# A change to a kernel

A Trainium2 kernel in raw Bass. Each change is traced through the code before it is run; then its result is given, and at the end why.

## The inputs

From the reference program:

~~~python
D_MODEL = 1024
BATCH = 1
SEQ = 256
DEPTH = 1
HEAD_DIM = 64
N_HEADS_MOBA = D_MODEL // HEAD_DIM // 2
N_HEADS_SWA = D_MODEL // HEAD_DIM // 2
N_KV_SWA = 2
N_HEADS = N_HEADS_MOBA + N_HEADS_SWA
D_MOBA = N_HEADS_MOBA * HEAD_DIM
D_SWA_Q = N_HEADS_SWA * HEAD_DIM
D_SWA_KV = N_KV_SWA * HEAD_DIM
D_MIX = D_MOBA + D_SWA_Q
D_IN = 3 * D_MOBA + D_SWA_Q + 2 * D_SWA_KV
MOBA_BLOCK = 256
MOBA_TOPK = 3
MOBA_QCHUNK = 32
SWA_WINDOW = 128
SWA_BLOCK = 128
REL_BUCKETS = 32
REL_MAX_DIST = 1024
N_EXPERTS = 32
TOP_K = 4
D_FF = 1024
SWIGLU_LIMIT = 7.0
SWIGLU_ALPHA = 1.702
EPS = 1e-5
NEG = -1e30
kernel_name = "hymba_moba_swa_sink_moe_adaln"
_drawn_inputs = setup_inputs
def setup_inputs(seed: int = 0) -> dict:
    key = jax.random.key(seed)
    ks = jax.random.split(key, 20)
    f32 = jnp.float32
    def nrm(k, shape, s):
        return jax.random.normal(k, shape, f32) * s
    return {
        "x": nrm(ks[0], (BATCH, SEQ, D_MODEL), 1.0),
        "c": nrm(ks[1], (BATCH, D_MODEL), 1.0),
        "g_attn": 1.0 + nrm(ks[2], (DEPTH, D_MODEL), 0.02),
        "w_ada": nrm(ks[3], (DEPTH, D_MODEL, 6 * D_MODEL), 0.5 * D_MODEL ** -0.5),
        "b_ada": nrm(ks[4], (DEPTH, 6 * D_MODEL), 0.02),
        "w_in": nrm(ks[5], (DEPTH, D_MODEL, D_IN), D_MODEL ** -0.5),
        "b_in": nrm(ks[6], (DEPTH, D_IN), 0.02),
        "w_out": nrm(ks[7], (DEPTH, D_MIX, D_MODEL), D_MIX ** -0.5),
        "b_out": nrm(ks[8], (DEPTH, D_MODEL), 0.02),
        "rel_table": nrm(ks[9], (REL_BUCKETS, N_HEADS), 0.5),
        "sinks": nrm(ks[10], (DEPTH, N_HEADS_SWA), 1.0),
        "g_ffn": 1.0 + nrm(ks[11], (DEPTH, D_MODEL), 0.02),
        "w_router": nrm(ks[12], (DEPTH, D_MODEL, N_EXPERTS), D_MODEL ** -0.5),
        "b_router": nrm(ks[13], (DEPTH, N_EXPERTS), 0.01),
        "w_gate_up": nrm(ks[14], (DEPTH, N_EXPERTS, D_MODEL, 2 * D_FF), D_MODEL ** -0.5),
        "b_gate_up": nrm(ks[15], (DEPTH, N_EXPERTS, 2 * D_FF), 0.02),
        "w_down": nrm(ks[16], (DEPTH, N_EXPERTS, D_FF, D_MODEL), D_FF ** -0.5),
        "b_down": nrm(ks[17], (DEPTH, N_EXPERTS, D_MODEL), 0.02),
        "g_final": 1.0 + nrm(ks[18], (D_MODEL,), 0.02),
    }
def setup_inputs(seed=0):
    import zlib
    import numpy as np
    out = dict(_drawn_inputs(seed))
    spreads = {}
    factors = {'g_attn': 7.695,
     'b_in': 6.587,
     'b_out': 5.025,
     'sinks': 23.02,
     'g_ffn': 3.731,
     'b_router': 5.731,
     'b_gate_up': 8.0,
     'b_down': 42.863,
     'g_final': 8.498}
    for name, (base, spread) in spreads.items():
        noise = np.random.default_rng([zlib.crc32(name.encode()), seed]).standard_normal(out[name].shape)
        drawn = base * np.exp(spread * noise) if base else spread * noise
        out[name] = __import__('jax').numpy.asarray(drawn.astype(out[name].dtype))
    for name, factor in factors.items():
        out[name] = (out[name] * factor).astype(out[name].dtype)
    return out
~~~

## The kernel

This version passes the check below. Parts that the changes do not touch are left out, as marked.

~~~python
from contextlib import ExitStack
import math
import concourse.bass as bass
from concourse import mybir
import numpy as np
P = 128
D = 1024
S = 256
TT = S // P
KT = D // P
DH = 64
NH = 16
NHM = 8
D_IN = 2304
NE = 32
# ... lines 16 to 25 left out
SLOTS = 64
PB = 4
ROUNDS = S // SLOTS
RING = 8
HT = KT // 2
CW = 512
EPB = 4
CPE = 6
ITERS = NE // EPB
HB = 4
# ... lines 36 to 41 left out
SHIFT_A, SCALE_A, GATE_A, SHIFT_F, SCALE_F, GATE_F = range(6)
ADA = [("ada", part * D + half * CW) for part in (SCALE_A, SHIFT_A, GATE_A, SHIFT_F, SCALE_F, GATE_F) for half in (0, 1)]
# ... lines 44 to 47 left out
POOL_ADA = 7, 8, 9, 11
PRE = len(HEAD_CHUNKS)
# ... lines 50 to 65 left out
def mask_rows():
    rows = np.zeros((2, NH), np.float32)
# ... lines 68 to 70 left out
def build(nc, x, vectors, w_ada, b_ada_row, w_in, b_in_row, w_out, b_out, rel_table,
          sinks, w_router, b_router, w_gate_up, b_gate_up, w_down, b_down, g_final, bucket_hot, masks,
          toeplitz, out):
    with ExitStack() as ctx:
        def sb(name, shape, dt=F32):
            return ctx.enter_context(nc.sbuf_tensor(name, shape, dt))
        def sem(name):
            return ctx.enter_context(nc.semaphore(name))
        bank = [ctx.enter_context(nc.psum_tensor(f"bank{i}", [P, 512], F32)) for i in range(8)]
        ring = sb("ring", [P, RING, KT, CW])
        x_rows = sb("x_rows", [P, TT, D])
        xn_rows = sb("xn_rows", [P, TT, D])
        hT = sb("hT", [P, KT, S])
        gates = sb("gates", [P, 2, D])
        ident = sb("ident", [P, P])
        ones = sb("ones", [P, P])
        earlier = sb("earlier", [P, P])
        slot_no = sb("slot_no", [P, SLOTS])
        col = sb("col", [P, 160])
        VECS = 90
        c_sb, ga_sb, gf_sb = col[:, 0:8], col[:, 8:16], col[:, 16:24]
        ba_sb, bi_sb = col[:, 24:72], col[:, 72:90]
        sc_sb = col[:, 90:98]
        nbq_sb = col[:, 98:106]
        mul_a, add_a = col[:, 106:114], col[:, 114:122]
        mul_f, add_f = col[:, 122:130], col[:, 130:138]
        stat = sb("stat", [P, 16])
        eps = stat[:, 14:15]
        sink_sb = sb("sink_sb", [P, NHM])
        nsink_sb = sb("nsink_sb", [P, NHM])
        table_sb = sb("table_sb", [BUCKETS + 2, NH])
        wr_sb = sb("wr_sb", [P, KT, NE])
        br_sb = sb("br_sb", [P, NE])
# ... lines 104 to 114 left out
        bias = late[:, 0:4096].rearrange("p (h n) -> p h n", h=NH)
        qT = late[:, 4096:6144].rearrange("p (b n) -> p b n", b=8)
        kT = late[:, 6144:7424].rearrange("p (b n) -> p b n", b=5)
        v_rows = late[:, 7424:8704].rearrange("p (t n) -> p t n", t=TT)
# ... lines 119 to 125 left out
        y_rows = piece(2 * 512).rearrange("p (h n) -> p h n", h=2)
# ... lines 127 to 136 left out
        top8, chosen, combine = route[:, :, 76:84], route[:, :, 84:116], route[:, :, 116:148]
        top_stat = route[:, :, 148:152]
        bdown_sb = gates[0:NE, 0, :]
        gfin = gates[:, 0, :]
        bgu = hT[:, :, :].rearrange("p k n -> p (k n)")
        half_in = [[sem(f"half_in{i}_{hf}") for hf in range(2)] for i in range(RING)]
# ... lines 143 to 153 stand in the diff
        sc_sig, sc_ready = sem("sc_sig"), sem("sc_ready")
        xn_ready, x_turned, hT_dve, hT_act = sem("xn_ready"), sem("x_turned"), sem("hT_dve"), sem("hT_act")
        mod_ready, ada_rows, ada_taken = sem("mod_ready"), sem("ada_rows"), sem("ada_taken")
        proj, proj_act, proj_dve = sem("proj"), sem("proj_act"), sem("proj_dve")
        scores, lows, exps, probs_ready = sem("scores"), sem("lows"), sem("exps"), sem("probs_ready")
        p_turned, pT_ready, o_ready, o_taken = sem("p_turned"), sem("pT_ready"), sem("o_ready"), sem("o_taken")
        mixed, x1_ready, xn1_ready, x1_turned = sem("mixed"), sem("x1_ready"), sem("xn1_ready"), sem("x1_turned")
        h2_dve, h2_act, logits_ready, top_ready = sem("h2_dve"), sem("h2_act"), sem("logits_ready"), sem("top_ready")
        top_exp, chosen_ready, places = sem("top_exp"), sem("chosen_ready"), sem("places")
        comb_ready, comb_turned, combT_ready = sem("comb_ready"), sem("comb_turned"), sem("combT_ready")
        routed = sem("routed")
        bdown_in, bgu_in = sem("bdown_in"), sem("bgu_in")
        picks, gathered, xT_ready = sem("picks"), sem("gathered"), sem("xT_ready")
        gate_cut, is_ready = sem("gate_cut"), sem("is_ready")
        sig_ready, act_ready = sem("sig_ready"), sem("act_ready")
        dve_e = sem("dve_e")
        act_turned, actT_ready, y_ready = sem("act_turned"), sem("actT_ready"), sem("y_ready")
        g_turned, gT_ready, scattered = sem("g_turned"), sem("gT_ready"), sem("scattered")
        moe_done, x2_ready, fin_ready = sem("moe_done"), sem("x2_ready"), sem("fin_ready")
        block = ctx.enter_context(nc.Block())
        G, U, T, Y = bank[4], bank[5], bank[6], bank[7]
        def wait_half(eng, n, hf, it=None):
            landed = 16 * (n // RING + 1)
            eng.wait_ge(half_in[n % RING][hf], landed if it is None else it * (16 * EPB * CPE // RING) + landed)
        def wait_chunk(eng, n):
            for hf in range(2):
                wait_half(eng, n, hf)
        def chunk_no(kind):
            return HEAD_CHUNKS.index(kind)
        JOB_CHUNK = [chunk_no(kind) for kind in (Q_M, K_M, V_M, Q_S, KV_S)]
# ... lines 184 to 190 stand in the diff
        X1_ORDER = ((0, 0), (0, 1), (1, 0), (1, 1))
        X2_ORDER = ((0, 0), (1, 0), (0, 1), (1, 1))
        def job_signal(job):
            return (half_used, 2) if job % 2 else (proj, 1)
        def wait_job(eng, job):
            if job % 2:
                eng.wait_ge(half_used, 2 * (JOB_CHUNK[job // 2] + 1))
            else:
                eng.wait_ge(proj, job // 2 + 1)
        def wait_experts(eng, it, e, chunks):
            eng.wait_ge(half_used, it * (2 * EPB * CPE) + 2 * (PRE + CPE * e + chunks))
# ... lines 202 to 214 left out
        def _(sp):
            for t in range(TT):
                sp.dma_start(x_rows[:, t, :], x[t * P:(t + 1) * P, :]).then_inc(x_in, 16)
            sp.dma_start(col[:, 0:VECS], vectors).then_inc(vec_in, 16)
            source = {"ada": w_ada, "in": w_in, "out": w_out}
            for n, (kind, first) in enumerate(HEAD_CHUNKS):
                if n == 3:
                    sp.wait_ge(line_copied, 1)
                if (kind, first) == KV_S:
                    sp.wait_ge(line_out, 16)
                    sp.dma_start(bias[:, :, :], bass.AP(toeplitz.tensor, toeplitz.offset, [[1, P], [384, NH], [1, S]])
                                 ).then_inc(bias_in, 16)
                w = min(CW, source[kind].shape[1] - first)
                for hf in range(2):
                    if n >= RING:
                        sp.wait_ge(half_used, 2 * (n - RING) + hf + 1)
# ... lines 231 to 236 stand in the diff
                        n = PRE + CPE * e + j
                        for hf in range(2):
                            sp.wait_ge(half_used, it * (2 * EPB * CPE) + (2 * (n - RING) + hf + 1))
                            rows = slice(hf * HT * P, (hf + 1) * HT * P)
                            if j < 4:
                                src = w_gate_up[bass.ds(p * EPB + e, 1), rows, j * CW:(j + 1) * CW]
                            else:
                                src = w_down[bass.ds(p * EPB + e, 1), rows, (j - 4) * CW:(j - 3) * CW]
                            sp.dma_start(ring[:, n % RING, hf * HT:(hf + 1) * HT],
                                         src.rearrange("a (k p) n -> p (a k) n", p=P)
                                         ).then_inc(half_in[n % RING][hf], 16)
            all_rounds(sp, load_experts)
            for t in range(TT):
                sp.wait_ge(fin_ready, t + 1)
                sp.dma_start(out[t * P:(t + 1) * P, :], xn_rows[:, t, :]).then_inc(result_out, 16)
            sp.wait_ge(result_out, 16 * TT)
        @block.gpsimd
        def _(pool):
            pool_steps = [0]
            def pool_ada_chunk(i):
# ... lines 257 to 259 left out
                pool.tensor_tensor(w, w, sc_sb.unsqueeze(2).broadcast_to([P, KT, CW]), ALU.mult).then_inc(pool_sum, 1)
                for rows in (4, 2, 1):
                    pool_steps[0] += 1
                    pool.wait_ge(pool_sum, pool_steps[0])
                    pool.tensor_tensor(w[:, 0:rows], w[:, 0:rows], w[:, rows:2 * rows], ALU.add
                                       ).then_inc(pool_sum if rows > 1 else pool_rows, 1)
            pool.memset(eps, EPS).then_inc(consts, 1)
            pool.memset(ones[:, :], 1.0).then_inc(consts, 1)
            pool.wait_ge(consts, 2)
            pool.affine_select(out=ident[:, :], in_=ones[:, :], compare_op=ALU.is_equal, fill=0.0,
# ... lines 270 to 276 stand in the diff
            pool.wait_ge(b_out_in, 16)
            pool.wait_ge(ada_taken, 2)
            pool.tensor_tensor(xn_rows[:, 0, :], xn_rows[:, 0, :], gates[:, 0, :], ALU.mult).then_inc(b_out_gated, 1)
            pool.wait_ge(b_out_gated, 1)
            for t in range(TT):
                pool.tensor_tensor(x_rows[:, t, :], x_rows[:, t, :], xn_rows[:, 0, :], ALU.add
                                   ).then_inc(b_out_added, 1)
            pool.wait_ge(sc_ready, 1)
# ... lines 285 to 287 left out
            pool.memset(slot_of[:, :, ROUNDS * NE:], -1.0).then_inc(pads, 1)
            pool.memset(weight_of[:, :, ROUNDS * NE:], 0.0).then_inc(pads, 1)
            pool.wait_ge(o_ready, NH)
            pool.memset(logit[:, :, NE:NE + 4], BIG).then_inc(pads, 1)
# ... lines 292 to 307 stand in the diff
                             accum_out=stat[:, t:t + 1]).then_inc(squares, 1)
# ... lines 309 to 338 stand in the diff
                    b_sb = (nbq_sb if dst is qT else bi_sb)[:, bias_col + j:bias_col + j + 1]
                    to, frm = (ap.rearrange("p (t n) -> p t n", t=TT)
                               for ap in (dst[:, blk + j, :], job_bank[job][:, j * S:(j + 1) * S]))
                    if dst is qT:
                        frm = frm[:, :, ::-1]
                    last = a.activation(to, frm, ACT.Identity,
                                        bias=b_sb, scale=-DH ** -0.5 if dst is qT else 1.0)
                last.then_inc(proj_act, 1)
# ... lines 347 to 349 left out
            def exp_head(h):
                a.wait_ge(lows, h + 1)
                a.activation(prob[:, h % PB, 0:256], prob[:, h % PB, 0:256], ACT.Exp, bias=lowest[:, h, 1:2],
                             scale=-1.0, accum_out=rowsum[:, h, 1:2])
# ... lines 354 to 356 left out
                a.activation(prob[:, h % PB, 256:384], prob[:, h % PB, 256:384], ACT.Exp, bias=lowest[:, h, 0:1],
                             scale=-1.0, accum_out=rowsum[:, h, 0:1]).then_inc(exps, 1)
            def take_pT(h):
# ... lines 360 to 362 left out
                a.activation(probT[:, h % 2, :], bank[2 + h % 2][:, 0:384], ACT.Copy).then_inc(pT_ready, 1)
            a.wait_ge(wr_in, 16 * 3)
# ... lines 365 to 370 left out
                if h >= 2:
                    take_pT(h - 2)
            def rms_rows(ready, order, pieces, before):
                a.activation(stat[:, 15:16], eps, ACT.Sqrt)
# ... lines 375 to 381 stand in the diff
                    if half == 0:
                        a.activation(stat[:, 8 + t:9 + t], stat[:, 4 + 2 * t:5 + 2 * t], ACT.Identity, bias=eps,
                                     scale=1.0 / D).then_inc(first_half, 1)
                    else:
# ... lines 386 to 392 stand in the diff
                a.wait_ge(mod_f_ready, 1)
                for k in range(4, KT):
                    last = a.activation(hT[:, k, t * P:(t + 1) * P], turned[t][1][:, (k % 4) * P:(k % 4 + 1) * P],
                                        ACT.Identity, bias=add_f[:, k:k + 1], scale=mul_f[:, k:k + 1])
# ... lines 397 to 401 left out
            a.dma_start(bgu[0:NE, :], b_gate_up).then_inc(bgu_in, 16)
            a.wait_ge(comb_turned, 1)
            a.activation(combT, U[0:NE, 0:S], ACT.Copy).then_inc(combT_ready, 1)
            def experts(it, p):
                for e in range(EPB):
                    u, odd = divmod(e, 2)
                    a.wait_ge(gate_cut, it * EPB + (e + 1))
                    a.activation(sig, gate, ACT.Sigmoid, scale=ALPHA).then_inc(sig_ready, 1)
                    if not odd:
                        a.wait_ge(g_turned, it * 2 + (u + 1))
                        a.wait_ge(scattered, it * 2 + (u + 1))
                        a.activation(gT.rearrange("p t s n -> p (t s n)"), G[:, :], ACT.Copy).then_inc(gT_ready, 1)
# ... lines 414 to 426 stand in the diff
            def link(ins):
# ... lines 428 to 443 stand in the diff
                if i > 6:
                    v.wait_ge(p_turned, NH)
# ... lines 446 to 459 stand in the diff
            v.tensor_tensor(add_a, bank[4][:, 8:16], ba_sb[:, SHIFT_A * KT:(SHIFT_A + 1) * KT], ALU.add)
            v.scalar_tensor_tensor(mul_a, mul_a, 1.0, ga_sb, ALU.add, ALU.mult).then_inc(mod_ready, 1)
            v.wait_ge(mod_ready, 1)
# ... lines 463 to 472 stand in the diff
                v.tensor_tensor(g, gate_bank[i][:, :], g, ALU.add).then_inc(ada_taken, 1)
            def take_v(job):
                wait_job(v, job)
                if job == 9:
                    for t in range(TT):
                        last = v.tensor_tensor(v_rows[:, t, 512:640], job_bank[job][:, t * P:(t + 1) * P],
# ... lines 479 to 482 left out
                last.then_inc(proj_dve, 1)
            v.wait_ge(same_in, 16 * 6)
# ... lines 485 to 535 left out
            def residual(half, t):
                if t == 0:
                    v.wait_ge(mixed, half + 1)
                else:
                    v.wait_ge(half_used, 2 * (chunk_no(("out", half * CW)) + 1))
                cols = slice(half * CW, (half + 1) * CW)
                link(v.tensor_tensor(xn_rows[:, t, cols], mixer_bank[half][t][:, :], gates[:, 0, cols], ALU.mult))
                v.tensor_tensor(x_rows[:, t, cols], x_rows[:, t, cols], xn_rows[:, t, cols], ALU.add
                                ).then_inc(x1_ready, 1)
            def normalise_rows(t):
                v.wait_ge(roots, 2 + t)
# ... lines 547 to 551 left out
            ada_chunk(10)
            residual(1, 0)
            normalise_rows(0)
            residual(1, 1)
            v.wait_ge(half_used, 2 * (chunk_no(ADA[9]) + 1))
# ... lines 557 to 563 stand in the diff
                for k in range(4):
# ... lines 565 to 570 stand in the diff
                link(v.tensor_tensor(logit[:, t, 0:NE], bank[t][:, 0:NE], br_sb[:, :], ALU.add))
                link(v.max(top8[:, t, :], logit[:, t, 0:NE]))
                v.tensor_scalar(top_stat[:, t, 0:1], top8[:, t, 0:1], -1.0, None, ALU.mult).then_inc(top_ready, 1)
                link(v.memset(top8[:, t, TOPK:8], BIG))
                link(v.match_replace(left[:, t, :], top8[:, t, :], logit[:, t, 0:NE + 4], -BIG))
                v.tensor_tensor(chosen[:, t, :], left[:, t, 0:NE], logit[:, t, 0:NE], ALU.is_lt
                                ).then_inc(chosen_ready, 1)
            v.wait_ge(places, 1)
# ... lines 579 to 585 stand in the diff
                        last = v.tensor_scalar(pick[:, t, i * SLOTS:(i + 1) * SLOTS], slot_no[:, :],
                                               slot_of[:, t, bass.ds(first + i, 1)], None, ALU.is_equal)
                last.then_inc(picks, 1)
            def weigh_tokens(first):
                for t in range(TT):
# ... lines 591 to 605 left out
            def experts(it, p):
                for e in range(EPB):
                    u, odd = divmod(e, 2)
                    before = it * (2 * EPB) + 2 * e
# ... lines 610 to 612 left out
                    wait_experts(v, it, e, 2)
                    v.tensor_scalar(gate, G[:, :], LIMIT, None, ALU.min).then_inc(gate_cut, 1)
                    v.wait_ge(gate_cut, it * EPB + (e + 1))
                    v.wait_ge(sig_ready, it * EPB + (e + 1))
                    v.tensor_tensor(gate, gate, sig, ALU.mult).then_inc(dve_e, 1)
                    wait_experts(v, it, e, 4)
                    v.tensor_scalar(up, U[:, :], LIMIT, -LIMIT, ALU.min, ALU.max).then_inc(dve_e, 1)
                    v.wait_ge(dve_e, before + 2)
                    v.scalar_tensor_tensor(act, up, 1.0, gate, ALU.add, ALU.mult).then_inc(act_ready, 1)
                    if not odd:
# ... lines 623 to 628 stand in the diff
                link(v.tensor_tensor(combine[:, t, :], combine[:, t, :], chosen[:, t, :], ALU.mult))
                link(v.tensor_reduce(top_stat[:, t, 1:2], combine[:, t, :], AX.X, ALU.add))
                link(v.reciprocal(top_stat[:, t, 2:3], top_stat[:, t, 1:2]))
                v.tensor_scalar(combine[:, t, :], combine[:, t, :], top_stat[:, t, 2:3], None, ALU.mult
                                ).then_inc(comb_ready, 1)
            mark_expert(0, 0)
            v.wait_ge(comb_ready, TT)
            for r in range(ROUNDS):
# ... lines 637 to 642 stand in the diff
            last.then_inc(routed, 1)
            take_gate(11)
            take_xT(0, 0)
            v.wait_ge(routed, 1)
# ... lines 647 to 657 stand in the diff
                v.scalar_tensor_tensor(xn_rows[:, t, :], x_rows[:, t, :], stat[:, 12 + t:13 + t], gfin,
                                       ALU.mult, ALU.mult).then_inc(fin_ready, 1)
        @block.tensor
        def _(pe):
            pe.wait_ge(hot_in, 48)
            pe.matmul(bank[7][0:NH, 0:384], table_sb[:, :], hot_sb, start=True, stop=True).then_inc(line_ready, 1)
            pe.wait_ge(consts, 5)
            for t in range(TT):
                pe.wait_ge(xn_ready, t + 1)
                for half in range(2):
                    for j in range(4):
                        k = 4 * half + j
                        last = pe.transpose(bank[2 * t + half][:, j * P:(j + 1) * P], xn_rows[:, t, k * P:(k + 1) * P],
                                            ident[:, :])
                    last.then_inc(x_turned, 1)
# ... lines 673 to 694 stand in the diff
                return job
            def ada_total(i):
                if i in POOL_ADA:
                    acc = ring[:, chunk_no(ADA[i]) % RING, 0]
# ... lines 699 to 706 stand in the diff
                else:
# ... lines 708 to 720 stand in the diff
                    ada_total(ADA.index(kind))
                    n += 1
                    continue
                wait_chunk(pe, n)
                if kind in (Q_M, K_M, Q_S):
# ... lines 726 to 734 stand in the diff
                n += 1
            def score(h):
                if h >= 2:
                    pe.wait_ge(lows, h - 1)
                rows = slice(DH * (h % 2), DH * (h % 2) + DH)
# ... lines 740 to 840 left out
            for t in range(TT):
                pe.wait_ge(h2_dve, t + 1)
                for k in range(KT):
                    if k == 4:
                        pe.wait_ge(h2_act, t + 1)
                    last = pe.matmul(bank[t][:, 0:NE], hT[:, k, t * P:(t + 1) * P], wr_sb[:, k, :],
# ... lines 847 to 863 stand in the diff
                    if k % 4 == 3:
                        last.then_inc(gathered, 1)
            def scatter(stop):
                for t in range(TT):
# ... lines 868 to 875 stand in the diff
                odd = e % 2
                for c in range(2):
                    n = PRE + CPE * e + 2 * g + c
                    for k in range(KT):
                        if k % HT == 0:
                            wait_half(pe, n, k // HT, it)
# ... lines 882 to 905 left out
            def experts(it, p, opening=False):
                for e in range(EPB):
                    u, odd = divmod(e, 2)
                    first = PRE + CPE * e
                    pe.wait_ge(is_ready, it * EPB + (e + 1))
# ... lines 911 to 913 left out
                    if odd:
                        pe.wait_ge(picks, it * 2 + (u + 2))
                        gather(it * EPB + e)
                    products(e, it, 0, G, None if odd else half_of_xT + 2)
                    if not odd:
                        if opening and u == 1:
# ... lines 920 to 925 stand in the diff
                        for t in range(TT):
                            for s in range(2):
                                last = pe.transpose(G[:, (2 * t + s) * P:(2 * t + s + 1) * P],
                                                    put[:, t, s * SLOTS:s * SLOTS + P], ident[:, :])
# ... lines 930 to 933 left out
                    pe.wait_ge(act_ready, it * EPB + (e + 1))
# ... lines 935 to 939 left out
                    pe.wait_ge(actT_ready, it * EPB + (e + 1))
                    if odd:
                        pe.wait_ge(xT_ready, half_of_xT + 4)
                    for c in range(2):
                        n = first + 4 + c
                        for k in range(KT):
                            if k % HT == 0:
                                wait_half(pe, n, k // HT, it)
                            blk, part = 2 * (k // 4) + k % 2, k % 4 // 2
                            for half in range(2):
                                rows = half ^ odd
# ... lines 951 to 959 left out
            for t in range(TT):
                pe.transpose(U[0:NE, t * P:(t + 1) * P], combine[:, t, :], ident[:, :]
                             ).then_inc(comb_turned if t else scattered, 1)
            pe.wait_ge(bgu_in, 16)
# ... lines 964 to 969 stand in the diff
           w_gate_up, b_gate_up, w_down, b_down, g_final):
    import concourse.bacc as bacc
    from concourse.bass_utils import run_bass_kernel_spmd
    def columns(a, tiles):
# ... lines 974 to 1004 left out
~~~

## The check

Each version is built for the chip and then run in the instruction-level simulator with its race detector on. The run must end, and the outputs must be finite and agree with the reference within bounds. A version can fail by a data race, a semaphore race, a deadlock, NaN or inf, wrong values, a read of memory that it has not written, or a refusal by the build. The simulator fills memory that was never written with NaN and refuses most reads of bytes that still belong to an earlier tile. The race detector takes semaphore waits and drains, with what follows from them, as order. Queue order serves between TensorE's matmuls and transposes, except in the row-tile case below; on another engine it does not order a compute instruction's write after an earlier compute instruction's read, whatever the distance. It also counts as data races, when nothing orders them, two engines on one PSUM bank and 32-partition quadrant, reads included; two matmuls from different row tiles of one tiling mode into one bank and quadrant; and two Pool instructions in which different Q7 cores both read or both write the same 16 partitions, the cores being counted from each operand's start partition. A wait on an engine's compute instruction covers its earlier compute instructions. Most reads of SBUF or PSUM bytes last written under another tensor's name are refused, padding included.

## Change 1, to the kernel above

~~~diff
--- before.py
+++ after.py
@@ -143,11 +143,12 @@
         half_used = sem("half_used")
         x_in, vec_in, same_in, hot_in = sem("x_in"), sem("vec_in"), sem("same_in"), sem("hot_in")
         line_out, bias_in, b_out_in = sem("line_out"), sem("bias_in"), sem("b_out_in")
-        moe_gated = sem("moe_gated")
+        moe_gated, x2_half_ready = sem("moe_gated"), sem("x2_half_ready")
         b_out_gated, b_out_added, pads = sem("b_out_gated"), sem("b_out_added"), sem("pads")
         gfin_in, result_out, wr_in = sem("gfin_in"), sem("result_out"), sem("wr_in")
         consts, line_ready, line_copied = sem("consts"), sem("line_ready"), sem("line_copied")
         dve = sem("dve")
+        counts, y_low_ready = sem("counts"), sem("y_low_ready")
         mod_f_ready, shift_taken = sem("mod_f_ready"), sem("shift_taken")
         pool_sum, pool_rows = sem("pool_sum"), sem("pool_rows")
         squares, first_half, roots = sem("squares"), sem("first_half"), sem("roots")
@@ -184,7 +185,7 @@
         KV_STEPS = {1: 0, 2: 1, 3: 2, 4: 3}
         OUT_STEPS = {8: ((0, 0),), 9: ((1, 0),), 10: ((0, 1),), 11: ((1, 1), (2, 0)), 12: ((2, 1),),
                      13: ((3, 0), (3, 1)), 15: ((4, 0), (4, 1)), 17: ((5, 0), (5, 1))}
-        job_bank = (bank[0], bank[1], bank[2], bank[3]) * 2 + (bank[5], bank[4])
+        job_bank = [bank[i] for i in (5, 6, 7, 3, 0, 1, 2, 3, 5, 4)]
         mixer_bank = (bank[5], bank[4]), (bank[0], bank[1])
         gate_bank = {4: bank[5], 5: bank[5], 10: bank[3], 11: bank[4]}
         turned = (bank[4], bank[6]), (bank[7], bank[5])
@@ -231,6 +232,19 @@
                     sp.dma_start(ring[:, n % RING, hf * HT:(hf + 1) * HT, 0:w],
                                  source[kind][hf * HT * P:(hf + 1) * HT * P, first:first + w].rearrange(
                                      "(k p) n -> p k n", p=P)).then_inc(half_in[n % RING][hf], 16)
+                if n == RING - 1:
+                    for t in range(TT):
+                        sp.dma_start(v_rows[:, t, 0:512], b_in_row[1024:1536].partition_broadcast(P)
+                                     ).then_inc(same_in, 16)
+                        sp.dma_start(v_rows[:, t, 512:640], b_in_row[2176:2304].partition_broadcast(P)
+                                     ).then_inc(same_in, 16)
+                    for i, part in enumerate((GATE_A, GATE_F)):
+                        sp.dma_start(gates[:, i, :], b_ada_row[part * D:(part + 1) * D].partition_broadcast(P)
+                                     ).then_inc(same_in, 16)
+                    for dst, src in ((sink_sb[:, :], sinks.partition_broadcast(P)),
+                                     (br_sb[:, :], b_router.partition_broadcast(P)),
+                                     (wr_sb[:, :, :], w_router.rearrange("(k p) n -> p k n", p=P))):
+                        sp.dma_start(dst, src).then_inc(wr_in, 16)
             def load_experts(it, p):
                 for e in range(EPB):
                     for j in range(CPE):
@@ -270,7 +284,7 @@
                                base=0, pattern=[[-1, P]], channel_multiplier=1).then_inc(consts, 1)
             pool.affine_select(out=earlier[:, :], in_=ones[:, :], compare_op=ALU.is_gt, fill=0.0,
                                base=0, pattern=[[1, P]], channel_multiplier=-1).then_inc(consts, 1)
-            pool.iota(slot_no[:, :], pattern=[[1, SLOTS]], base=0, channel_multiplier=0,
+            pool.iota(slot_no[:, :], pattern=[[1, SLOTS]], base=2 * S, channel_multiplier=0,
                       allow_small_or_imprecise_dtypes=True).then_inc(consts, 1)
             pool.wait_ge(x_turned, 4)
             pool.dma_start(xn_rows[:, 0, :], b_out.partition_broadcast(P)).then_inc(b_out_in, 16)
@@ -292,16 +306,18 @@
             pool_ada_chunk(POOL_ADA[-1])
             pool.wait_ge(scattered, 2)
             pool.dma_start(gfin, g_final.partition_broadcast(P)).then_inc(gfin_in, 16)
-            for n, (half, t) in enumerate(X2_ORDER):
-                x2, xg = (a.rearrange("p (c h n) -> p h c n", c=2, h=2)[:, half]
+            for t in range(TT):
+                x2, xg = (a.rearrange("p (c h n) -> p h c n", c=2, h=2)[:, 0]
                           for a in (x_rows[:, t, :], xn_rows[:, t, :]))
-                pool.wait_ge(moe_gated, n + 1)
-                pool.tensor_tensor(x2, x2, xg, ALU.add).then_inc(x2_ready, 1)
+                pool.wait_ge(moe_gated, t + 1)
+                pool.tensor_tensor(x2, x2, xg, ALU.add).then_inc(x2_half_ready, 1)
         @block.scalar
         def _(a):
             a.dma_start(table_sb[0:BUCKETS, :], rel_table).then_inc(hot_in, 16)
             a.dma_start(table_sb[BUCKETS:BUCKETS + 2, :], masks).then_inc(hot_in, 16)
             a.dma_start(hot_sb, bucket_hot).then_inc(hot_in, 16)
+            a.wait_ge(vec_in, 16)
+            a.activation(sc_sb, c_sb, ACT.Sigmoid).then_inc(sc_sig, 1)
             a.wait_ge(x_in, 16 * TT)
             for t in range(TT):
                 a.activation(xn_rows[:, t, :], x_rows[:, t, :], ACT.Square,
@@ -309,30 +325,16 @@
             a.wait_ge(consts, 1)
             a.wait_ge(squares, TT)
             a.activation(stat[:, 2:4], stat[:, 0:2], ACT.Sqrt, bias=eps, scale=1.0 / D).then_inc(roots, 1)
-            a.wait_ge(vec_in, 16)
-            a.activation(sc_sb, c_sb, ACT.Sigmoid).then_inc(sc_sig, 1)
             a.wait_ge(line_ready, 1)
             a.activation(line_sb, bank[7][0:NH, 0:384], ACT.Copy, scale=-1.0).then_inc(line_copied, 1)
             a.wait_ge(line_copied, 1)
             a.dma_start(toeplitz, line_sb).then_inc(line_out, 16)
-            for t in range(TT):
-                a.dma_start(v_rows[:, t, 0:512], b_in_row[1024:1536].partition_broadcast(P)).then_inc(same_in, 16)
-                a.dma_start(v_rows[:, t, 512:640], b_in_row[2176:2304].partition_broadcast(P)).then_inc(same_in, 16)
-            for i, part in enumerate((GATE_A, GATE_F)):
-                a.dma_start(gates[:, i, :], b_ada_row[part * D:(part + 1) * D].partition_broadcast(P)
-                            ).then_inc(same_in, 16)
-            for dst, src in ((sink_sb[:, :], sinks.partition_broadcast(P)),
-                             (br_sb[:, :], b_router.partition_broadcast(P)),
-                             (wr_sb[:, :, :], w_router.rearrange("(k p) n -> p k n", p=P))):
-                a.dma_start(dst, src).then_inc(wr_in, 16)
             a.wait_ge(mod_ready, 1)
             for k in range(KT):
                 if k % 4 == 0:
                     a.wait_ge(x_turned, 3 + k // 4)
-                last = a.activation(hT[:, k, P:2 * P], bank[2 + k // 4][:, (k % 4) * P:(k % 4 + 1) * P],
-                                    ACT.Identity, bias=add_a[:, k:k + 1], scale=mul_a[:, k:k + 1])
-                if k % 4 == 3:
-                    last.then_inc(hT_act, 1)
+                a.activation(hT[:, k, P:2 * P], bank[2 + k // 4][:, (k % 4) * P:(k % 4 + 1) * P],
+                             ACT.Identity, bias=add_a[:, k:k + 1], scale=mul_a[:, k:k + 1]).then_inc(hT_act, 1)
             def take_job(job, dst, blk, bias_col, n):
                 wait_job(a, job)
                 for j in range(n):
@@ -375,7 +377,7 @@
                 for n, (half, t) in enumerate(order):
                     xg, x2 = (r[:, t, :].rearrange("p (c h n) -> p h c n", c=pieces, h=2)[:, half]
                               for r in (xn_rows, x_rows))
-                    a.wait_ge(ready, n + 1)
+                    a.wait_ge(*ready(n, half, t))
                     a.activation(xg, x2, ACT.Square,
                                  accum_out=stat[:, 4 + 2 * t + half:5 + 2 * t + half]).then_inc(squares, 1)
                     a.wait_ge(squares, 2 * before - TT + n + 1)
@@ -386,7 +388,7 @@
                         a.wait_ge(first_half, before + t - TT + 1)
                         a.activation(stat[:, 10 + t:11 + t], stat[:, 5 + 2 * t:6 + 2 * t], ACT.Sqrt,
                                      bias=stat[:, 8 + t:9 + t], scale=1.0 / D).then_inc(roots, 1)
-            rms_rows(x1_ready, X1_ORDER, 1, TT)
+            rms_rows(lambda n, half, t: (x1_ready, n + 1), X1_ORDER, 1, TT)
             a.dma_start(bdown_sb, b_down).then_inc(bdown_in, 16)
             for t in range(TT):
                 a.wait_ge(x1_turned, 2 * t + 2)
@@ -414,13 +416,11 @@
                     a.wait_ge(act_turned, it * EPB + (e + 1))
                     a.activation(actT, T[:, :], ACT.Copy).then_inc(actT_ready, 1)
                     wait_experts(a, it, e, 6)
-                    lo, hi = (y_rows[0:SLOTS, odd, :], Y[0:SLOTS, :]), (y_rows[SLOTS:P, 1 - odd, :], Y[SLOTS:P, :])
                     if not odd:
                         a.wait_ge(scattered, it * 2 + (u + 1))
-                    a.activation(*lo, ACT.Copy)
-                    a.activation(*hi, ACT.Copy).then_inc(y_ready, 1)
+                    a.activation(y_rows[SLOTS:P, 1 - odd, :], Y[SLOTS:P, :], ACT.Copy).then_inc(y_ready, 1)
             all_rounds(a, experts)
-            rms_rows(x2_ready, X2_ORDER, 2, 2 * TT)
+            rms_rows(lambda n, half, t: (x2_ready if half else x2_half_ready, t + 1), X2_ORDER, 2, 2 * TT)
         @block.vector
         def _(v):
             own = [0]
@@ -428,16 +428,12 @@
                 own[0] += 1
                 ins.then_inc(dve, 1)
                 v.wait_ge(dve, own[0])
-            v.wait_ge(roots, 1)
-            link(v.reciprocal(stat[:, 6:8], stat[:, 2:4]))
-            for t in range(TT):
-                v.tensor_scalar(xn_rows[:, t, :], x_rows[:, t, :], stat[:, 6 + t:7 + t], None, ALU.mult
-                                ).then_inc(xn_ready, 1)
             v.wait_ge(sc_sig, 1)
             v.tensor_tensor(sc_sb, c_sb, sc_sb, ALU.mult).then_inc(sc_ready, 1)
             v.tensor_scalar(nbq_sb[:, 0:4], bi_sb[:, 0:4], -DH ** -0.5, None, ALU.mult)
             v.tensor_scalar(nbq_sb[:, 4:8], bi_sb[:, 12:16], -DH ** -0.5, None, ALU.mult)
             def ada_chunk(i):
+                rows = KT - 1 if i < 4 else KT
                 n = chunk_no(ADA[i])
                 wait_half(v, n, 0)
                 acc, w = ada_acc[i % 2], ring[:, n % RING]
@@ -446,14 +442,20 @@
                 elif i >= 2:
                     v.wait_ge(half_used, 2 * (chunk_no(ADA[i - 2]) + 1))
                 link(v.tensor_scalar(acc, w[:, 0, :], sc_sb[:, 0:1], None, ALU.mult))
-                for k in range(1, KT - 1):
+                for k in range(1, rows - 1):
                     if k == HT:
                         wait_half(v, n, 1)
                     link(v.scalar_tensor_tensor(acc, w[:, k, :], sc_sb[:, k:k + 1], acc, ALU.mult, ALU.add))
-                v.scalar_tensor_tensor(acc, w[:, KT - 1, :], sc_sb[:, KT - 1:KT], acc, ALU.mult, ALU.add
+                v.scalar_tensor_tensor(acc, w[:, rows - 1, :], sc_sb[:, rows - 1:rows], acc, ALU.mult, ALU.add
                                        ).then_inc(ada_rows, 1)
             v.wait_ge(sc_ready, 1)
-            for i in range(4):
+            ada_chunk(0)
+            v.wait_ge(roots, 1)
+            link(v.reciprocal(stat[:, 6:8], stat[:, 2:4]))
+            for t in range(TT):
+                v.tensor_scalar(xn_rows[:, t, :], x_rows[:, t, :], stat[:, 6 + t:7 + t], None, ALU.mult
+                                ).then_inc(xn_ready, 1)
+            for i in range(1, 4):
                 ada_chunk(i)
             v.wait_ge(half_used, 8)
             link(v.tensor_tensor(mul_a, bank[4][:, 0:8], ba_sb[:, SCALE_A * KT:(SCALE_A + 1) * KT], ALU.add))
@@ -463,10 +465,8 @@
             for k in range(KT):
                 if k % 4 == 0:
                     v.wait_ge(x_turned, 1 + k // 4)
-                last = v.tensor_scalar(hT[:, k, 0:P], bank[k // 4][:, (k % 4) * P:(k % 4 + 1) * P],
-                                       mul_a[:, k:k + 1], add_a[:, k:k + 1], ALU.mult, ALU.add)
-                if k % 4 == 3:
-                    last.then_inc(hT_dve, 1)
+                v.tensor_scalar(hT[:, k, 0:P], bank[k // 4][:, (k % 4) * P:(k % 4 + 1) * P],
+                                mul_a[:, k:k + 1], add_a[:, k:k + 1], ALU.mult, ALU.add).then_inc(hT_dve, 1)
             def take_gate(i):
                 v.wait_ge(half_used, 2 * (chunk_no(ADA[i]) + 1))
                 g = gates[:, i // 10, (i % 2) * CW:(i % 2 + 1) * CW]
@@ -557,7 +557,6 @@
             link(v.tensor_tensor(mul_f, bank[2][:, 24:32], ba_sb[:, SCALE_F * KT:(SCALE_F + 1) * KT], ALU.add))
             v.scalar_tensor_tensor(mul_f, mul_f, 1.0, gf_sb, ALU.add, ALU.mult).then_inc(mod_f_ready, 1)
             normalise_rows(1)
-            take_gate(10)
             v.wait_ge(mod_f_ready, 1)
             for t in range(TT):
                 v.wait_ge(x1_turned, 2 * t + 1)
@@ -565,6 +564,7 @@
                     last = v.tensor_scalar(hT[:, k, t * P:(t + 1) * P], turned[t][0][:, k * P:(k + 1) * P],
                                            mul_f[:, k:k + 1], add_f[:, k:k + 1], ALU.mult, ALU.add)
                 last.then_inc(h2_dve, 1)
+            take_gate(10)
             v.wait_ge(pads, 3)
             for t in range(TT):
                 v.wait_ge(logits_ready, t + 1)
@@ -579,7 +579,6 @@
             first = slot_of[:, :, 0:NE]
             link(v.scalar_tensor_tensor(first, bank[2][:, 0:TT * NE].rearrange("p (t e) -> p t e", t=TT), 2.0 * S,
                                         chosen[:, :, :], ALU.add, ALU.mult))
-            link(v.tensor_scalar(first, first, 2.0 * S, None, ALU.subtract))
             def pick_tokens(first):
                 for t in range(TT):
                     for i in range(2):
@@ -623,6 +622,10 @@
                         v.wait_ge(g_turned, it * 2 + (u + 1))
                         pick_tokens(it * EPB + (e + 2))
                         weigh_tokens(it * EPB + (e + 2))
+                    wait_experts(v, it, e, 6)
+                    if not odd:
+                        v.wait_ge(scattered, it * 2 + (u + 1))
+                    v.tensor_copy(y_rows[0:SLOTS, odd, :], Y[0:SLOTS, :]).then_inc(y_low_ready, 1)
             pick_tokens(0)
             for t in range(TT):
                 v.wait_ge(top_exp, t + 1)
@@ -637,6 +640,7 @@
                 weights = v.tensor_copy(weight_of[:, :, r * NE:(r + 1) * NE], combine[:, :, :])
             link(weights)
             weigh_tokens(0)
+            v.wait_ge(counts, 1)
             v.tensor_reduce(peak[0:1, 0:1], bank[3][0:1, 0:NE], AX.X, ALU.max)
             for r in range(1, ROUNDS):
                 last = v.tensor_scalar(slot_of[:, :, r * NE:(r + 1) * NE], first, float(r * SLOTS), None, ALU.subtract)
@@ -647,11 +651,15 @@
             all_rounds(v, experts)
             v.wait_ge(gfin_in, 16)
             for n, (half, t) in enumerate(X2_ORDER):
-                v.wait_ge(moe_done, t + 1)
-                xg, gt = (a.rearrange("p (c h n) -> p h c n", c=2, h=2)[:, half]
-                          for a in (xn_rows[:, t, :], gates[:, 1, :]))
-                v.tensor_tensor(xg, bank[2 * t + half][:, :].rearrange("p (c n) -> p c n", c=2), gt, ALU.mult
-                                ).then_inc(moe_gated, 1)
+                v.wait_ge(moe_done, n + 1)
+                x2, xg, gt = (a.rearrange("p (c h n) -> p h c n", c=2, h=2)[:, half]
+                              for a in (x_rows[:, t, :], xn_rows[:, t, :], gates[:, 1, :]))
+                gated = v.tensor_tensor(xg, bank[2 * t + half][:, :].rearrange("p (c n) -> p c n", c=2), gt, ALU.mult)
+                if half == 0:
+                    gated.then_inc(moe_gated, 1)
+                else:
+                    link(gated)
+                    v.tensor_tensor(x2, x2, xg, ALU.add).then_inc(x2_ready, 1)
             for t in range(TT):
                 v.wait_ge(roots, 2 + TT + t)
                 link(v.reciprocal(stat[:, 12 + t:13 + t], stat[:, 10 + t:11 + t]))
@@ -673,22 +681,16 @@
             n = 0
             job = 0
             summed = 0
-            def free_bank(job):
-                if job >= 4:
-                    before = job - 4
-                    if before in (4, 5):
-                        pe.wait_ge(proj_dve, before - 3)
-                    else:
-                        pe.wait_ge(proj_act, before + 1 if before < 4 else before - 1)
             def columns(n, blocks, job):
                 for b0 in range(0, len(blocks), 2):
-                    free_bank(job)
+                    if job == 7:
+                        pe.wait_ge(proj_act, 4)
                     for j, w_of in enumerate(blocks[b0:b0 + 2]):
                         for k in range(KT):
-                            if job == 0 and j == 0 and k == 4:
-                                pe.wait_ge(hT_dve, 2)
-                                pe.wait_ge(hT_act, 2)
-                            last = pe.matmul(bank[job % 4][:, j * S:(j + 1) * S], w_of(k), hT[:, k, :],
+                            if job == 0 and j == 0:
+                                pe.wait_ge(hT_dve, k + 1)
+                                pe.wait_ge(hT_act, k + 1)
+                            last = pe.matmul(job_bank[job][:, j * S:(j + 1) * S], w_of(k), hT[:, k, :],
                                              start=(k == 0), stop=(k == KT - 1))
                     last.then_inc(*job_signal(job))
                     job += 1
@@ -699,8 +701,18 @@
                     pe.wait_ge(pool_rows, POOL_ADA.index(i) + 1)
                 else:
                     acc = ada_acc[i % 2]
+                if i < 4:
+                    n = chunk_no(ADA[i])
+                    wait_half(pe, n, 1)
+                    pe.wait_ge(sc_ready, 1)
+                    for m in range(HB):
+                        pe.matmul(bank[4][:, 4 * i + m:4 * i + m + 1], ring[:, n % RING, KT - 1, m * P:(m + 1) * P],
+                                  sc_sb[:, KT - 1:KT], start=(m == 0), stop=False)
+                if i not in POOL_ADA:
                     pe.wait_ge(ada_rows, i + 1 if i < 7 else 8)
                 if i in GATE_CHUNKS:
+                    if i == 4:
+                        pe.wait_ge(proj_act, 1)
                     if i == 5:
                         pe.wait_ge(ada_taken, 1)
                     pe.matmul(gate_bank[i][:, :], ones[:, :], acc, start=True, stop=True).then_inc(half_used, 2)
@@ -708,13 +720,11 @@
                     at = 4 * (i if i < 4 else i - 2)
                     for m in range(HB):
                         last = pe.matmul((bank[4] if i < 8 else bank[2])[:, at + m:at + m + 1], acc[:, m * P:(m + 1) * P],
-                                         ones[:, 0:1], start=True, stop=True)
+                                         ones[:, 0:1], start=(i >= 4), stop=(i >= 4 or m == HB - 1))
                     last.then_inc(half_used, 2)
             for i in range(4):
                 ada_total(i)
             n = 4
-            pe.wait_ge(hT_dve, 1)
-            pe.wait_ge(hT_act, 1)
             for kind in HEAD_CHUNKS[n:chunk_no(KV_S)]:
                 slot = ring[:, n % RING]
                 if kind in ADA:
@@ -726,9 +736,8 @@
                     job = columns(n, [lambda k, m=m: slot[:, k, m * P:(m + 1) * P] for m in range(HB)], job)
                 else:
                     for t in range(TT):
-                        free_bank(job)
                         for k in range(KT):
-                            last = pe.matmul(bank[job % 4][:, :], hT[:, k, t * P:(t + 1) * P], slot[:, k, :],
+                            last = pe.matmul(job_bank[job][:, :], hT[:, k, t * P:(t + 1) * P], slot[:, k, :],
                                              start=(k == 0), stop=(k == KT - 1))
                         last.then_inc(*job_signal(job))
                         job += 1
@@ -847,17 +856,19 @@
                                      start=(k == 0), stop=(k == KT - 1))
                 last.then_inc(logits_ready, 1)
             ada_total(11)
-            pe.wait_ge(chosen_ready, TT)
+            pe.wait_ge(chosen_ready, 1)
             pe.matmul(bank[2][:, 0:NE], earlier[:, :], chosen[:, 0, :], start=True, stop=True)
             pe.matmul(bank[2][:, NE:2 * NE], ones[:, :], chosen[:, 0, :], start=True, stop=False)
-            pe.matmul(bank[2][:, NE:2 * NE], earlier[:, :], chosen[:, 1, :], start=False, stop=True)
+            pe.wait_ge(chosen_ready, TT)
+            pe.matmul(bank[2][:, NE:2 * NE], earlier[:, :], chosen[:, 1, :], start=False, stop=True).then_inc(places, 1)
             pe.matmul(bank[3][:, 0:NE], ones[:, :], chosen[:, 0, :], start=True, stop=False)
-            pe.matmul(bank[3][:, 0:NE], ones[:, :], chosen[:, 1, :], start=False, stop=True).then_inc(places, 1)
+            pe.matmul(bank[3][:, 0:NE], ones[:, :], chosen[:, 1, :], start=False, stop=True).then_inc(counts, 1)
             total = [[bank[2 * t + half] for half in range(2)] for t in range(TT)]
             def gather(evacuated=None):
                 for k in range(KT):
                     if k == 4 and evacuated is not None:
                         pe.wait_ge(y_ready, evacuated)
+                        pe.wait_ge(y_low_ready, evacuated)
                     for t in range(TT):
                         last = pe.matmul((T, Y)[k // 4][:, (k % 4) * P:(k % 4 + 1) * P], xn_rows[:, t, k * P:(k + 1) * P],
                                          pick[:, t, :], start=(t == 0), stop=(t == TT - 1))
@@ -868,8 +879,8 @@
                     for half in range(2):
                         last = pe.matmul(total[t][half][:, :], gT[:, t, half, :], y_rows[:, half, :],
                                          start=False, stop=stop)
-                    if stop:
-                        last.then_inc(moe_done, 1)
+                        if stop:
+                            last.then_inc(moe_done, 1)
                 if not stop:
                     last.then_inc(scattered, 1)
             def products(e, it, g, to, second_half):
@@ -920,6 +931,7 @@
                             begin_totals()
                         if not (opening and u == 0):
                             pe.wait_ge(y_ready, it * EPB + e)
+                            pe.wait_ge(y_low_ready, it * EPB + e)
                             pe.wait_ge(gT_ready, it * 2 + u)
                             scatter(False)
                         pe.wait_ge(gate_cut, it * EPB + (e + 1))
@@ -964,6 +976,7 @@
             experts(0, 0, opening=True)
             bodies = all_rounds(pe, experts, begin=1)
             pe.wait_ge(y_ready, bodies * EPB)
+            pe.wait_ge(y_low_ready, bodies * EPB)
             pe.wait_ge(gT_ready, bodies * 2)
             scatter(True)
 def kernel(x, c, g_attn, w_ada, b_ada, w_in, b_in, w_out, b_out, rel_table, sinks, g_ffn, w_router, b_router,
~~~

### Trace

1. The hunks in order.
- Semaphores `x2_half_ready`, `counts`, `y_low_ready` are added.
- `job_bank` becomes 5,6,7,3,0,1,2,3,5,4.
- Nine broadcast and weight DMAs move from ACT to SP, after chunk 7.
- The `slot_no` base becomes 512, and the subtraction on `first` goes.
- Pool adds only half 0 of x2; DVE adds half 1.
- ACT computes the sigmoid first. `hT_act` and `hT_dve` count each k.
- `rms_rows` takes a wait function. ACT copies only the high half of Y, DVE the low half.
- DVE runs `ada_chunk(0)` before the norm. Chunks 0 to 3 sum 7 rows; PE adds row 7 in bank 4.
- `take_gate(10)` moves later.
- `free_bank` goes. `places` splits off `counts`, and `moe_done` counts halves.

2. The DMA move. `same_in` still gets 4 + 2 = 6 increments of 16, and `wr_in` three; the waits are `16 * 6` and `16 * 3`. SP passes `line_copied` at n == 3 before issuing them, so they follow the same event as on ACT. Chunks 0 to 7 need no `half_used`, so nothing blocks SP before n == 7 except that wait, which needs only `hot_in` and ACT's earlier work. Destinations keep their names.

3. Start of ACT and DVE. ACT waits `vec_in`, then `x_in`; both DMAs precede chunk 0 on SP. DVE waits `sc_sig`, makes `sc_sb`, runs chunk 0 and then waits `roots`. Could PE and DVE lock? Chunk 0 needs `half_in` and `sc_ready`; the printed wait on an earlier chunk starts at `i >= 2`. PE waits for `xn_ready` meanwhile, and DVE reaches that without PE. No cycle.

4. Chunks 0 to 3. With rows = 7, DVE writes k = 0, then 1 to 5 with the half-1 wait at k = 4, then row 6 with `ada_rows`. PE waits half 1 and `sc_ready`, then multiplies row 7 by `sc_sb[:, 7:8]`. Do the written bits survive? For i = 0, m = 0 has start=True and clears the bits of bank 4 in all four quadrants, as the Trainium skill's PSUM page states. Columns 1 to 3 find a clear bit and overwrite; the four `acc` matmuls find set bits and add. For i = 1, m = 0 clears the bits of columns 0 to 3, whose data stay and whose group is done; i = 3 likewise ends on columns 12 to 15. DVE reads after `half_used` 8. The local `n` in `ada_total` does not touch the outer n. For i >= 4, start is True as before. Pool chunks skip the `ada_rows` wait but wait `pool_rows`.

5. Banks of the jobs. Jobs 4 to 9 keep their old banks; only 0 to 2 move.
- Job 0, bank 5: nothing printed uses it earlier. `ada_total(4)` writes it after `proj_act` 1. If its chunk preceded Q_M this would hang; the chunk order is left out, and the wait fits only a later place.
- Job 2, bank 7: the line matmul was read by ACT before any `hT_act`, and job 0 waits `hT_act` 1 to 8.
- Job 3, bank 3: ACT read it for k = 4 to 7, covered by `hT_act` 8.
- Jobs 4 and 5, banks 0 and 1: covered by `hT_dve` 8. Job 6, bank 2: by `hT_act` 8.
- Job 7, bank 3 again: `proj_act` 4 means that jobs 0 to 3 are taken.
- Later users of banks 6 and 7 are partly left out; a head's scores need qT and kT, so they come after `proj_act` 3 in data terms.

The removed waits before V_M guarded reuse that no longer occurs.

6. hT waits. Job 0, j = 0 waits k + 1 on both counters; eight increments come from each engine. j = 1 and later jobs follow in PE order. JOB_CHUNK puts Q_M at job 0, so the removed waits before the loop are replaced.

7. Slots. A chosen token now holds rank + 512, an unchosen one 0. Round r subtracts 64r: rank 70 in round 1 gives 518, matching slot 6. Unchosen values 0 to -192 and pads of -1 never meet 512 to 575. A chosen token out of its round gives at least 320 but below 512, or 576 and up. All are exact in fp32. The linked write of `first` precedes its readers. Other readers of `slot_no` in `weigh_tokens` are left out.

8. Routing. PE writes bank 2 after `chosen_ready` 1; DVE is then on t = 1 reading bank 1, and its `mul_f` read of bank 2 came earlier. `places` covers the bank 2 matmuls; bank 3 is written while DVE reads bank 2, a different bank. `peak` now waits `counts`. The late `take_gate(10)` reads bank 3 before `chosen_ready`, hence before PE writes bank 3.

9. Y halves. ACT reads Y[64:128] and DVE Y[0:64]: disjoint quadrants of bank 7, which the PSUM page allows at once. Both wait chunk 6 of the expert, and `scattered` on even e. First trip: `scattered` 1 comes from the transpose of `combine`; it = 1, u = 0 needs 3, namely that one, the opening's u = 1 scatter and this expert's. Is a cycle made by DVE waiting at the end of e? PE's down projection of e needs `act_ready`, `actT_ready` and, if odd, `xT_ready`; the printed tail of the DVE body holds no xT take, so it must lie earlier in the body or on a left-out line. Picks for e + 2 precede the wait. Next writers of Y: the odd gather waits y_low for e (expert e - 1), which DVE posts before it enters e; the even expert waits the same before its scatter. The final wait is bodies * 4. No y_rows write overtakes a scatter read.

10. Tail. With stop, PE counts (t0,h0)=1, (t0,h1)=2, (t1,h0)=3, (t1,h1)=4. X2_ORDER as (half, t) is (0,0),(1,0),(0,1),(1,1), so n + 1 matches. Pool gets `moe_gated` 1 and 2 for t = 0, 1. DVE links its half-1 product before its add. ACT's waits give t + 1 on the counter for each half, and its Square overwrites xg only after the adder has read it. The final scale follows `roots`, which carries Pool's add through ACT. Pool touches SBUF only.

11. Weighing. The riskiest new access is PE's row-7 seed in bank 4, closed by start=(m == 0) with the accumulating `acc` matmuls directly behind it; next is the shared read of bank 7, closed by the quadrant split and `y_low_ready`. Remaining doubt lies in left-out lines: the chunk order and other uses of `slot_no`. The printed lines predict a clean run.

Verdict before the run: it passes the check (chance of passing: 84 in 100).

### Result

The version passed the check.

## Why change 1 passed

A near version failed with a data race:

~~~text
PsumBankConflict: PSUM bank conflict (core 0): PE WRITE(bank0) and the earlier DVE READ(bank0) both use PSUM bank 0, partitions 0-31, and nothing orders them: the earlier instruction is DVE instruction #41 and engine PE is only synchronized with DVE instructions through #38.
[cut]
~~~

From that version to this one:

~~~diff
--- before.py
+++ after.py
@@ -186,5 +186,5 @@
         OUT_STEPS = {8: ((0, 0),), 9: ((1, 0),), 10: ((0, 1),), 11: ((1, 1), (2, 0)), 12: ((2, 1),),
                      13: ((3, 0), (3, 1)), 15: ((4, 0), (4, 1)), 17: ((5, 0), (5, 1))}
-        job_bank = (bank[0], bank[1], bank[2], bank[3]) * 2 + (bank[5], bank[4])
+        job_bank = [bank[i] for i in (5, 6, 7, 3, 0, 1, 2, 3, 5, 4)]
         mixer_bank = (bank[5], bank[4]), (bank[0], bank[1])
         gate_bank = {4: bank[5], 5: bank[5], 10: bank[3], 11: bank[4]}
@@ -682,14 +682,8 @@
             job = 0
             summed = 0
-            def free_bank(job):
-                if job >= 4:
-                    before = job - 4
-                    if before in (4, 5):
-                        pe.wait_ge(proj_dve, before - 3)
-                    else:
-                        pe.wait_ge(proj_act, before + 1 if before < 4 else before - 1)
             def columns(n, blocks, job):
                 for b0 in range(0, len(blocks), 2):
-                    free_bank(job)
+                    if job == 7:
+                        pe.wait_ge(proj_act, 4)
                     for j, w_of in enumerate(blocks[b0:b0 + 2]):
                         for k in range(KT):
@@ -697,5 +691,5 @@
                                 pe.wait_ge(hT_dve, k + 1)
                                 pe.wait_ge(hT_act, k + 1)
-                            last = pe.matmul(bank[job % 4][:, j * S:(j + 1) * S], w_of(k), hT[:, k, :],
+                            last = pe.matmul(job_bank[job][:, j * S:(j + 1) * S], w_of(k), hT[:, k, :],
                                              start=(k == 0), stop=(k == KT - 1))
                     last.then_inc(*job_signal(job))
@@ -718,4 +712,6 @@
                     pe.wait_ge(ada_rows, i + 1 if i < 7 else 8)
                 if i in GATE_CHUNKS:
+                    if i == 4:
+                        pe.wait_ge(proj_act, 1)
                     if i == 5:
                         pe.wait_ge(ada_taken, 1)
@@ -741,7 +737,6 @@
                 else:
                     for t in range(TT):
-                        free_bank(job)
                         for k in range(KT):
-                            last = pe.matmul(bank[job % 4][:, :], hT[:, k, t * P:(t + 1) * P], slot[:, k, :],
+                            last = pe.matmul(job_bank[job][:, :], hT[:, k, t * P:(t + 1) * P], slot[:, k, :],
                                              start=(k == 0), stop=(k == KT - 1))
                         last.then_inc(*job_signal(job))
~~~

The fragile place is job 0. This change posts `hT_dve` once per `k`, and PE now waits only `hT_dve, k + 1` and `hT_act, k + 1` before each of its first eight matmuls. So the first matmul starts once a single block of `hT` exists, while DVE still has three reads of bank 0 ahead, from `bank[k // 4]` for k = 1 to 3.

What keeps this right is `job_bank = [bank[i] for i in (5, 6, 7, 3, 0, 1, 2, 3, 5, 4)]` with the output `job_bank[job][:, j * S:(j + 1) * S]`. Job 0 writes bank 5, which those reads never touch. Banks 0 to 3 are reused only after job 0 has waited both counters up to 8.

The near version has the same per-k waits but writes `bank[job % 4]`, bank 0 for job 0. Its message names a PE write and a DVE read of bank 0, with PE synchronized only through #38 while the read is #41. Likely #38 is k = 0 and #41 is k = 3.

The kernel before the change also used bank 0. There one `hT_dve` increment stood for four blocks, so `pe.wait_ge(hT_dve, 1)` covered every bank 0 read.

The deciding rule comes from the check's text and from the PSUM page: two engines on one bank and quadrant need an order.

On a chip. No chip run of this version is shown, and a pass in the simulator leaves that open.

The trace in hindsight. The forecast was right. Steps 5 and 6 decide it: job 0 in bank 5, and eight waits on each counter before later jobs. The trace kept these apart. It never said that the per-k waits made bank 0 unsafe for job 0, and step 11 instead called the row-7 seed in bank 4 the riskiest access. Job 1 in bank 6 got no line of its own.

Step 5's placing of chunk 4 after Q_M, step 7's other readers of `slot_no`, and step 9's place for the xT take rested on left-out lines. The pass settles for the simulator that none of these hangs or gives values outside the bounds.

To carry over. When a wait on a PSUM reader is split into finer counts so that matmuls start sooner, check whether the matmul's output bank is one that the reader still has blocks to read from. Data readiness of the operand does not free the bank.
